# A change to a kernel

A Trainium2 kernel in raw Bass. Each change is traced through the code before it is run; then its result is given, and at the end why.

## The inputs

From the reference program:

~~~python
D_MODEL = 1024
BATCH = 1
SEQ = 512
DEPTH = 1
ATTN_HEADS = 8
ATTN_KV_HEADS = 2
ATTN_GROUP = ATTN_HEADS // ATTN_KV_HEADS
ATTN_HEAD_DIM = 64
ATTN_WIDTH = ATTN_HEADS * ATTN_HEAD_DIM
KV_WIDTH = ATTN_KV_HEADS * ATTN_HEAD_DIM
WINDOW = 128
ATTN_BLOCK = 128
HGRN_HEADS = 4
HGRN_DK = 128
HGRN_DV = 128
HGRN_WIDTH = HGRN_HEADS * HGRN_DK
HGRN_V_WIDTH = HGRN_HEADS * HGRN_DV
HGRN_CHUNK = 32
N_BRANCHES = 2
IN_WIDTH = ATTN_WIDTH + 2 * KV_WIDTH + 2 * HGRN_WIDTH + 2 * HGRN_V_WIDTH + N_BRANCHES * D_MODEL
PEER_HEADS = 8
PEER_N_KEYS = 128
PEER_N_EXPERTS = PEER_N_KEYS * PEER_N_KEYS
PEER_KEY_DIM = 128
PEER_TOPK = 16
PEER_TOKEN_BLOCK = 128
EPS = 1e-6
MASK_VALUE = -1e30
NSA_HEADS = 8
NSA_KV_GROUPS = 2
NSA_HPG = NSA_HEADS // NSA_KV_GROUPS
NSA_HEAD_DIM = 64
NSA_WIDTH = NSA_HEADS * NSA_HEAD_DIM
NSA_KV_WIDTH = NSA_KV_GROUPS * NSA_HEAD_DIM
CMP_BLOCK = 32
CMP_STRIDE = 16
CMP_HIDDEN = 128
SLC_BLOCK = 64
SLC_TOPK = 16
WINDOW_2 = 512
N_BRANCH = 3
MLA_HEADS = 8
def setup_inputs(seed=0):
    out = dict(first_inputs(seed))
    for name, value in second_inputs(seed + 1).items():
        if name != "x":
            out[name + "_2"] = value
    return out
def setup_inputs(seed=0):
    import zlib
    import numpy as np
    out = dict(_drawn_inputs(seed))
    spreads = {}
    factors = {'hgrn_lb_logits': 4.482,
     'hgrn_norm_g': 3.29,
     'norm_final_g': 2.875,
     'ada_b_2': 8.0,
     'norm_g_2': 8.0,
     'cmp_pos_2': 8.0,
     'cmp_k_w1_2': 6.258,
     'cmp_k_w2_2': 5.691,
     'q_norm_g_2': 8.0,
     'w_q_up_2': 2.933,
     'kv_norm_g_2': 8.0,
     'final_norm_g_2': 2.843}
    for name, (base, spread) in spreads.items():
        noise = np.random.default_rng([zlib.crc32(name.encode()), seed]).standard_normal(out[name].shape)
        drawn = base * np.exp(spread * noise) if base else spread * noise
        out[name] = __import__('jax').numpy.asarray(drawn.astype(out[name].dtype))
    for name, factor in factors.items():
        out[name] = (out[name] * factor).astype(out[name].dtype)
    return out
~~~

## The kernel

This version passes the check below. Parts that the changes do not touch are left out, as marked.

~~~python
from contextlib import ExitStack
import numpy as np
import concourse.bass as bass
from concourse import mybir
F32 = mybir.dt.float32
F32R = mybir.dt.float32r
BF16 = mybir.dt.bfloat16
I32 = mybir.dt.int32
U32 = mybir.dt.uint32
ALU = mybir.AluOpType
ACT = mybir.ActivationFunctionType
AX = mybir.AxisListType
P = 128
T = 512
# ... lines 15 to 20 stand in the diff
CHUNK = 32
EXP_N = 128
TOPK = 16
NCMP = 31
RING = 3
NBANK = 8
GRP = 4
VEC = {}
_at = 0
for _n, _w in (("norm_mix_g", 8), ("hgrn_norm_g", 1), ("norm_ffn_g", 8), ("norm_final_g", 8), ("lb0", 4), ("lb1", 4),
               ("ada_b", 24), ("norm_g_2", 8), ("q_norm_g", 2), ("kv_norm_g", 1), ("final_norm_g", 8), ("c", 8)):
    VEC[_n] = (_at, _w)
    _at += _w
NVEC = _at
# ... lines 35 to 44 left out
PAN = {}
# ... lines 46 to 53 left out
def program(nc, io):
    top = ExitStack()
    def sb(stack, name, shape, dt=F32):
        return stack.enter_context(nc.sbuf_tensor(name, shape, dt))
    used = set()
    def sems(stack, names):
        out = [stack.enter_context(nc.semaphore(n)) for n in names.split()]
        used.update(s.num for s in out)
        return out
    def recycle():
# ... lines 64 to 66 left out
        with nc.Block() as block:
            @block.sync
            def _(sp):
                for lo, hi in zip(starts, ends):
                    sp.sem_clear(range(lo, hi + 1))
        used.clear()
    ps = top.enter_context(nc.psum_tensor("ps", [P, 8, 512], F32))
    xT = sb(top, "xT", [P, KD, T])
    acts = ExitStack()
    act_hi, act_lo = (acts.enter_context(nc.sbuf_tensor(n, [P, KD, T], F32R, side="right")) for n in ("act_hi", "act_lo"))
    cf = sb(top, "cf", [P, NCST])
    cb = sb(top, "cb", [P, NCSB], BF16)
    vecs = sb(top, "vecs", [P, NVEC])
    mod = sb(top, "mod", [P, 24])
    gain2 = sb(top, "gain2", [P, KD])
    def cst(name):
        a, w = CST[name]
        return cf[:, a:a + w]
    def vec(name, k=0):
        a = VEC[name][0] + k
        return vecs[:, a:a + 1]
# ... lines 88 to 90 left out
    class Chain:
        def __init__(self, eng, sem):
            self.eng, self.sem, self.n = eng, sem, 0
        def __call__(self, ins):
            self.n += 1
            ins.then_inc(self.sem, 1)
            self.eng.wait_ge(self.sem, self.n)
    u_rows = nc.dram_tensor("u_rows", [EXP_N * EXP_N, D], F32, kind="Internal").ap()
    class Turner:
        def __init__(self):
            self.loaded = [top.enter_context(nc.semaphore(f"tn_loaded{k}")) for k in range(3)]
            self.stored = [top.enter_context(nc.semaphore(f"tn_stored{k}")) for k in range(3)]
            self.turned = top.enter_context(nc.semaphore("tn_turned"))
# ... lines 104 to 109 left out
        def load(self, sp):
            j, n = self.n_load, len(self.src) * self.unit
            if j - self.first >= n:
                sp.wait_ge(self.turned, j - n + self.unit)
            k = (j - self.first) // self.unit % len(self.src)
            sp.dma_start(self.src[k], io["u"][j:j + self.unit].rearrange("j p k e -> p j k e")).then_inc(self.loaded[k], 16)
            self.n_load += self.unit
# ... lines 117 to 119 left out
        def after(self, sp):
# ... lines 121 to 124 left out
            for q in range(4):
                sp.dma_start(rows[:, q * 256:(q + 1) * 256].rearrange("(b l) d -> l b d", l=32),
                             self.dst[k][32 * q:32 * q + 32].rearrange("l j b k d -> l (j b) (k d)")).then_inc(self.stored[k], 16)
# ... lines 128 to 131 left out
        def drain(self, sp):
            for k in range(3):
                if self.stores[k]:
                    sp.wait_ge(self.stored[k], 64 * self.stores[k])
        def turn(self, v):
            unit, x = divmod(self.n_turn - self.first, self.unit)
            a, b = unit % len(self.src), unit % len(self.dst)
            if x == 0:
                self.loads[a] += 1
                v.wait_ge(self.loaded[a], 16 * self.loads[a])
                if self.filled[b]:
                    v.wait_ge(self.stored[b], 64 * self.filled[b])
                self.filled[b] += 1
            nc.vector.transpose(self.dst[b][:, x], self.src[a][:, x].rearrange("p k (b l) -> p b k l", b=4)).then_inc(self.turned, 1)
            self.n_turn += 1
    turner = Turner()
    with ExitStack() as st:
        (loaded,) = sems(st, "const_loaded")
        block = st.enter_context(nc.Block())
        @block.sync
        def _(sp):
            sp.dma_start(xT[:], io["x"]).then_inc(loaded, 16)
            sp.dma_start(vecs[:], io["vecs"]).then_inc(loaded, 16)
            sp.dma_start(cf[:], io["cf"]).then_inc(loaded, 16)
            sp.dma_start(cb[:].bitcast(mybir.dt.uint16), io["cb"]).then_inc(loaded, 16)
            sp.wait_ge(loaded, 64)
    class Weights:
        def __init__(self, st, name, first):
            self.first, self.begun = first, False
            self.raw = sb(st, name + "_raw", [P, RING, KD, P])
            self.hi = sb(st, name + "_whi", [P, 2, KD, P], F32R)
            self.lo = sb(st, name + "_wlo", [P, 2, KD, P], F32R)
            self.hi_ready, self.lo_ready = sems(st, f"{name}_hi_ready {name}_lo_ready")
            self.loaded = sems(st, " ".join(f"{name}_loaded{i}" for i in range(RING)))
        def load(self, sp, i):
            sp.dma_start(self.raw[:, i % RING], io["panels"][self.first + i]).then_inc(self.loaded[i % RING], 16)
        def make_hi(self, act, i):
            act.wait_ge(self.loaded[i % RING], 16 * (i // RING + 1))
            nc.scalar.activation(self.hi[:, i % 2], self.raw[:, i % RING], ACT.Copy).then_inc(self.hi_ready, 1)
        def make_lo(self, pool, i):
# ... lines 172 to 188 stand in the diff
                def _(sp):
                    if ahead is not None:
                        ahead.begun = True
                        for i in range(RING):
                            ahead.load(sp, i)
                    if store is not None:
                        for k in range(kt):
                            sp.wait_ge(y_ready, k + 1)
                            sp.dma_start(store[:, k], dst[:, k]).then_inc(stored, 16)
# ... lines 198 to 212 stand in the diff
                        nc.scalar.activation(both(dst_hi[:, k]), normed(k), ACT.Copy).then_inc(hi_ready, 1)
# ... lines 214 to 228 stand in the diff
                        if k % 2 == 0:
                            v.wait_ge(lo_pool, k // 2)
                        else:
                            make_lo(k - 2)
                            v.wait_ge(lo_dve, (k - 1) // 2)
                    out = normed(k) if dst is None else dst[:, k]
                    ins = nc.vector.scalar_tensor_tensor(out=out, in0=both(src[:, k]), scalar=gain(k), in1=both(rstd[:]),
                                                         op0=ALU.mult, op1=ALU.mult)
                    if shift is not None:
                        step(ins)
                        ins = nc.vector.tensor_scalar(out, out, shift(k), None, ALU.add)
                    ins.then_inc(y_ready, 1)
                if dst is None:
                    v.wait_ge(hi_ready, kt)
                    make_lo(kt - 1)
            if dst is None:
                @block.gpsimd
                def _(pool):
                    if ahead is not None:
                        for i in range(2):
                            ahead.make_lo(pool, i)
                    for k in range(0, kt, 2):
                        pool.wait_ge(hi_ready, k + 1)
                        nc.gpsimd.tensor_tensor(both(dst_lo[:, k]), normed(k), both(dst_hi[:, k]).bitcast(F32),
                                                ALU.subtract).then_inc(lo_pool, 1)
    def panel_stage(name, first, specs, side_load=None, weights=None):
# ... lines 255 to 263 left out
        with ExitStack() as st:
            weights = weights or Weights(st, name, first)
            whi, wlo, hi_ready, lo_ready = weights.hi, weights.lo, weights.hi_ready, weights.lo_ready
            bank_ready, evac_act, evac_dve, dve, actc = sems(
# ... lines 268 to 280 left out
            def _(sp):
                sides = [p for u, p in enumerate(panel_of) if specs[u]["kind"] == "U"][turner.unit - 1::turner.unit]
                for i in range(n):
                    if i >= RING:
                        sp.wait_ge(lo_ready, i - RING + 1)
# ... lines 286 to 308 left out
            def _(pool):
                for i in range(2 if weights.begun else 0, n):
                    weights.make_lo(pool, i)
            @block.vector
            def _(v):
                chain = Chain(v, dve)
                for u, s in enumerate(specs):
                    if s["on"] == "dve":
                        evac(v, u, chain)
                    if s["kind"] == "U":
                        turner.turn(v)
            @block.tensor
            def _(pe):
                for u, s in enumerate(specs):
# ... lines 323 to 333 left out
                    pe.wait_ge(hi_ready, i + 1)
# ... lines 335 to 350 left out
    def attention_stage(name, jobs, units, chunks=NT, turns=0):
# ... lines 352 to 354 left out
        with ExitStack() as st:
# ... lines 356 to 360 left out
            scores_ready, negmax_ready, exp_ready, prob_ready, turned, copied, pv_done, unit_out, dve, sinkexp = sems(
# ... lines 362 to 369 left out
                def _(sp):
                    turner.fill(sp)
                    for x in range(turns):
                        turner.after(sp)
            @block.tensor
            def _(pe):
# ... lines 376 to 386 left out
                for i in range(n + 4):
                    if i < n:
# ... lines 389 to 392 left out
                        bias = job["bias"]
# ... lines 394 to 414 left out
            def _(v):
# ... lines 416 to 427 left out
                done = 0
                for j in range(n + 4):
                    if j < n:
# ... lines 431 to 437 left out
                            chain(nc.vector.tensor_scalar(m[:, 1:2], m[:, 0:1], job["scale"], job["sink"], ALU.mult, ALU.max))
                            nc.vector.tensor_scalar(m[:, 1:2], m[:, 1:2], -1.0, None, ALU.mult).then_inc(negmax_ready, 1)
                        else:
                            nc.vector.tensor_scalar(m[:, 1:2], m[:, 0:1], -job["scale"], None, ALU.mult).then_inc(negmax_ready, 1)
# ... lines 442 to 450 left out
            def _(act):
# ... lines 452 to 462 left out
                for j in range(n + 2):
                    if j < n:
# ... lines 465 to 471 left out
                        ins = nc.scalar.activation(prob[:, j % NPB, 0:job["n"]], ps[:, score_banks[j % NS], 0:job["n"]], ACT.Exp,
                                                   bias=nm, scale=job["scale"], accum_out=r[:, 0:1])
# ... lines 474 to 501 left out
    def emit(name, on, pe, evac, after, *pre):
        return dict(kind="X", name=name, on=on, pe=pe, evac=evac, after=after, pre=pre)
    def with_turns(panels, flip, func=ACT.Copy):
        out, turns = [], []
        for i, (name, dst) in enumerate(panels):
# ... lines 507 to 509 left out
            def turn(bank, buf=buf):
# ... lines 511 to 535 left out
    def running_sum(_, chain):
        src, dst = bA, bB
        for s in (1, 2, 4, 8, 16):
# ... lines 539 to 542 left out
            src, dst = dst, src
# ... lines 544 to 553 left out
    def own(name, on, evac, *pre):
        return dict(kind="N", name=name, on=on, evac=evac, pre=pre)
    specs = [own("lb logits", "dve", lower_logits),
             own("lb exps", "act", lambda _, c: nc.scalar.activation(lbx[:, 1:3], lbx[:, 1:3], ACT.Exp), "lb logits"),
             own("lb", "dve", lower_bound, "lb exps")]
# ... lines 559 to 592 left out
            def _(sp):
                turner.drain(sp)
# ... lines 595 to 598 left out
    with ExitStack() as st:
        sinks = sb(st, "sinks", [P, HEADS])
        (sk,) = sems(st, "sinks_loaded")
        with nc.Block() as block:
            @block.sync
            def _(sp):
                sp.dma_start(sinks[:], io["sinks"].partition_broadcast(P)).then_inc(sk, 16)
                sp.wait_ge(sk, 16)
# ... lines 607 to 609 left out
        for g, h in enumerate(order):
            base, i = 64 * (h // 4), h % 4
            for b in range(NT):
# ... lines 613 to 616 left out
                jobs.append(dict(scores=[(qT[rows, i, b * P:(b + 1) * P], kT[rows, k0:k0 + nk], 0, nk)], n=nk,
                                 scale=0.125, bias=[(cb[:, a0:a0 + nk], 0, nk)], gate=None, sink=sinks[:, h:h + 1],
                                 group=g, query=b, chunk0=2 - nk // P))
        def window_pv():
            def pv(g, bank, pt):
# ... lines 622 to 624 left out
                for b in range(NT):
                    for c in ((1,) if b == 0 else (0, 1)):
                        kt = b - 1 + c
# ... lines 628 to 632 left out
            def f(bank, chain):
                chain(nc.vector.tensor_copy(yat[:], bank))
                chain(nc.vector.tensor_copy(y_hi[:, i], yat[:]))
                return nc.vector.tensor_tensor(y_lo[:, i], yat[:], y_hi[:, i].bitcast(F32), ALU.subtract)
# ... lines 637 to 647 left out
    with ExitStack() as st:
# ... lines 649 to 653 left out
        S = dict(zip(names, sems(st, " ".join("hg_" + x for x in names))))
        block = st.enter_context(nc.Block())
        @block.sync
        def _(sp):
            for x in range(T_HG):
                turner.after(sp)
            turner.drain(sp)
        @block.scalar
        def _(act):
            for t in range(NT):
                act.wait_ge(S["turned"], t + 1)
                nc.scalar.activation(tok[:, :, t], ps[:, t % 2].rearrange("p (h d) -> p h d", h=HG), ACT.Copy).then_inc(S["tokc"], 1)
            for t in range(NT):
                act.wait_ge(S["o"], t + 1)
                nc.scalar.activation(hf[:, :, t * P:(t + 1) * P], ps[:, 6 + t % 2].rearrange("p (h s) -> p h s", h=HG),
                                     ACT.Copy).then_inc(S["oe"], 1)
# ... lines 670 to 739 left out
                if c < NC_ - 1:
                    ds(c)
                if c % 4 == 1 and c // 4 + 1 < NT:
                    amat(c // 4 + 1)
                if c % 4 == 3:
                    out(c // 4)
    with ExitStack() as st:
        yt = sb(st, "yt", [P, 2, T])
        rt = sb(st, "rt", [P, 2, T])
        sq = sb(st, "sq", [P, HG, T])
        names = ("sq mean root r y hi lo dve").split()
        S = dict(zip(names, sems(st, " ".join("hn_" + x for x in names))))
        block = st.enter_context(nc.Block())
        @block.scalar
        def _(act):
            nc.scalar.activation(sq[:], hf[:], ACT.Square).then_inc(S["sq"], 1)
            for h in range(HG):
# ... lines 757 to 763 stand in the diff
        @block.tensor
        def _(pe):
            pe.wait_ge(S["sq"], 1)
            for h in range(HG):
                nc.tensor.matmul(ps[:, h], cst("mean128"), sq[:, h], start=True, stop=True).then_inc(S["mean"], 1)
        @block.vector
        def _(v):
# ... lines 771 to 777 stand in the diff
            for h in range(HG):
                v.wait_ge(S["hi"], h + 1)
                nc.vector.tensor_tensor(y_lo[:, 4 + h], hg[:, h], y_hi[:, 4 + h].bitcast(F32), ALU.subtract).then_inc(S["lo"], 1)
    b1h.close()
    if io["stop"] == "hgrn":
        return
    with ExitStack() as st:
        ga = sb(st, "ga", [P, 2, T])
        gh = sb(st, "gh", [P, 2, T])
        part = sb(st, "part", [P, 2, T])
        m_hi = sb(st, "m_hi", [P, KD, T], F32R)
        m_lo = sb(st, "m_lo", [P, KD, T], F32R)
        specs = []
# ... lines 791 to 793 left out
            def f(bank, chain):
                chain(nc.vector.tensor_tensor(gh[:, m % 2], bank, gh[:, m % 2], ALU.mult))
                chain(nc.vector.tensor_tensor(part[:, m % 2], part[:, m % 2], gh[:, m % 2], ALU.add))
                chain(nc.vector.tensor_copy(m_hi[:, m], part[:, m % 2]))
                return nc.vector.tensor_tensor(m_lo[:, m], part[:, m % 2], m_hi[:, m].bitcast(F32), ALU.subtract)
# ... lines 799 to 806 left out
        for m in range(KD):
            specs.append(dict(kind="T", src=(m_hi, m_lo, ALLK), on="dve", after=[31],
                              evac=lambda bank, chain, m=m: nc.vector.tensor_tensor(xT[:, m], bank, xT[:, m], ALU.add)))
# ... lines 810 to 815 left out
            def _(sp):
                turner.drain(sp)
# ... lines 818 to 825 left out
    ND = 2
# ... lines 827 to 836 left out
    def top16(chain, n, src, values, where, rest):
        width = src(0).shape[-1]
        for half in range(2):
# ... lines 840 to 845 left out
            if half == 0:
                for r in range(n):
                    ins = nc.vector.match_replace(rest[:, r, 0:width], values(r)[:, s], src(r), -3.0e38)
                src = lambda r: rest[:, r, 0:width]
                chain(ins)
        return ins
    with ExitStack() as stq:
# ... lines 853 to 856 left out
        (keys_loaded,) = sems(stq, "keys_loaded")
        def scores(i):
            def f(bank):
                if i == 0:
                    nc.tensor.wait_ge(keys_loaded, 16)
                for t in range(NT):
                    mm = nc.tensor.matmul(bank[:, t * P:(t + 1) * P], q_ring[:, i % NQ, t * P:(t + 1) * P], keys[:, i],
                                          start=True, stop=True)
                return mm
# ... lines 866 to 871 left out
            def _(sp):
                sp.dma_start(keys[:], io["keys"]).then_inc(keys_loaded, 16)
        weights = Weights(stq, "pq", PAN["peerq"])
        norm_stage("n2", xT, KD, cst("mean1024"), lambda k: vec("norm_ffn_g", k), dst_hi=act_hi, dst_lo=act_lo, ahead=weights, keep=rows_n2)
        specs = []
# ... lines 877 to 892 left out
            def _(sp):
                turner.drain(sp)
    acts.close()
    gates = io["gates"]
    with ExitStack() as st:
# ... lines 898 to 986 left out
        S = dict(zip(names.split(), sems(st, " ".join("gx_" + x for x in names.split()))))
        stored = sems(st, "gx_stored0 gx_stored1")
        ada_loaded = sems(st, "gx_ada_loaded0 gx_ada_loaded1")
        u_landed = sems(st, " ".join(f"gx_u_landed{k}" for k in range(NU)))
        v_landed = sems(st, " ".join(f"gx_v_landed{k}" for k in range(NV)))
        ud_landed = sems(st, " ".join(f"gx_ud_landed{k}" for k in range(RJ)))
        vd_landed = sems(st, " ".join(f"gx_vd_landed{k}" for k in range(RJ)))
        gj_landed = sems(st, " ".join(f"gx_gj_landed{k}" for k in range(2)))
        block = st.enter_context(nc.Block())
# ... lines 996 to 1060 left out
        def _(v):
            step = Chain(v, S["dve"])
# ... lines 1063 to 1093 left out
            def finish(x):
# ... lines 1095 to 1100 left out
                for a in range(2):
                    dst = turn_in[:, a, t] if t < ND else ptile[:, x % 2, a]
# ... lines 1103 to 1142 left out
            def dot(n):
# ... lines 1144 to 1151 left out
                nc.vector.tensor_tensor_reduce(out=junk[:, n % 2], in0=u_slot[n % NU], in1=hrows[:, n // NPICK], scale=1.0, scalar=0.0,
                                               op0=ALU.mult, op1=ALU.add, accum_out=dots[:, g % 2, x:x + 1]).then_inc(S["dot"], 1)
# ... lines 1154 to 1160 left out
            def add_row(n):
# ... lines 1162 to 1168 left out
                else:
                    v.wait_ge(S["pv"], n)
                    nc.vector.scalar_tensor_tensor(out=out, in0=row, scalar=by, in1=out, op0=ALU.mult, op1=ALU.add).then_inc(S["pv"], 1)
            def add(x):
                t = (ND, 0, 1, ND + 1)[x]
                v.wait_ge(S["oturn"], x + 1)
                for c in range(2):
                    dst = xT[:, 4 * c:4 * c + 4, t * P:(t + 1) * P]
# ... lines 1177 to 1194 left out
        def _(act):
# ... lines 1196 to 1206 left out
            nc.scalar.activation(c_act[:], vecs[:, a:a + KD], ACT.Silu).then_inc(S["c_act"], 1)
            for g in range(6):
# ... lines 1209 to 1211 left out
                nc.scalar.activation(ada_row[:, g % 2], ps[0:1, 2 + g % 2], ACT.Copy).then_inc(S["ada_copied"], 1)
# ... lines 1213 to 1225 left out
            for n in range(NSTEP):
                act.wait_ge(S["built"], n + 1)
                s = n // PER
                if n % PER == 0 and s >= 2:
                    act.wait_ge(stored[s % 2], 16 * (s // 2))
                nc.scalar.activation(stage[:, s % 2, :, n % PER * TB:(n % PER + 1) * TB],
                                     ps[:, 2 + n % 2].rearrange("p (t c) -> p c t", t=TB), ACT.Copy).then_inc(S["copied"], 1)
# ... lines 1233 to 1248 left out
        def _(pe):
# ... lines 1250 to 1273 left out
            def turn(a, src):
# ... lines 1275 to 1277 left out
            def turn_out(x):
# ... lines 1279 to 1287 left out
                src = out_ab[:, t] if t < ND else acc[:, t - ND]
# ... lines 1289 to 1315 left out
            turn(2, lambda t: gate[:, t].rearrange("p h k -> p (h k)")).then_inc(S["turned"], 1)
# ... lines 1317 to 1332 left out
                if j == PERT + 6:
                    turn_out(0)
            for x in range(1, NT):
                turn_out(x)
    pr.close()
    recycle()
    if io["stop"] == "peer":
        return
# ... lines 1341 to 1348 stand in the diff
    zz = sb(b2, "zz", [P, KD, T])
    cq = sb(b2, "cq", [P, 2, T])
    ckv = sb(b2, "ckv", [P, 1, T])
    tabs = sb(b2, "tabs", [P, 4, T])
    kcr = sb(b2, "kcr", [P, 32])
    vcr = sb(b2, "vcr", [P, 2, 64])
    pcT = sb(b2, "pcT", [P, 2, T])
    with ExitStack() as st:
        posi = sb(st, "posi", [P, T], I32)
        ang = sb(st, "ang", [P, 2, T])
        turn = sb(st, "turn", [P, 2, T])
        tmp = sb(st, "rope_tmp", [P, 2, T])
        flip = sb(st, "flip", [P, 3, T])
        w1 = sb(st, "w1", [P, 2, 16, P])
        w2 = sb(st, "w2", [P, 2, 64])
        cpos = sb(st, "cpos", [P, 16])
        kb = sb(st, "kb", [P, 2, 16, 2, NCMP])
        hid = sb(st, "hid", [P, 2, 2, 32])
        ktmp = sb(st, "ktmp", [P, 32])
# ... lines 1368 to 1373 stand in the diff
            sp.dma_start(w2[:], io["w2"]).then_inc(cmp_loaded, 16)
            sp.dma_start(w1[:], io["w1"]).then_inc(cmp_loaded, 16)
        TWO_PI = 2 * np.pi
        C1 = 6.28125
        C2 = float(np.float32(np.round((TWO_PI - C1) * 2.0 ** 21) / 2.0 ** 21))
        C3 = float(np.float32(TWO_PI - C1 - C2))
        MAGIC = 1.5 * 2.0 ** 23
        LIM = 3.1415925
# ... lines 1382 to 1400 left out
            def f(bank, chain):
                nc.vector.tensor_tensor(tmp[rows, slot], bank[rows], tabs[rows, k], ALU.mult)
                chain(nc.vector.tensor_tensor(x, x, tabs[rows, k + 1], ALU.mult))
                return nc.vector.tensor_tensor(x, x, tmp[rows, slot], ALU.add)
# ... lines 1405 to 1448 left out
            def f(bank):
                c0 = CSB["cmp_bias"][0] + q * 256
                r = slice(64 * g, 64 * g + 64)
                for h in range(4):
                    nc.tensor.matmul(bank[:, h * 32:h * 32 + 32], q2[r, h, q * P:(q + 1) * P], kcr[r],
                                     start=h == 0, stop=False, skip_group_check=True)
                return nc.tensor.matmul(bank[:, 0:128], identb, cb[:, c0:c0 + 128], start=False, stop=True, skip_group_check=True)
            return f
        def cmp_less_max(q, g):
            def f(bank, chain):
                s4 = bank[:, 0:128].rearrange("p (h k) -> p h k", h=4)
                top = stat[:, q, 0, 4 * g:4 * g + 4]
                chain(nc.vector.tensor_reduce(top, s4, AX.X, ALU.max))
                return nc.vector.tensor_tensor(sc[:, q, 4 * g:4 * g + 4], s4, top.unsqueeze(2).broadcast_to([P, 4, 32]), ALU.subtract)
# ... lines 1463 to 1473 left out
            def f(bank):
                for q in range(NT):
                    mm = nc.tensor.transpose(bank[:, q * P:(q + 1) * P], sc[:, q, 4 * g:4 * g + 4].rearrange("p h k -> p (h k)"), ident)
                return mm
            return f
        def latent_mean(sq, mean):
            def f(bank):
                for k, x in enumerate(sq):
                    mm = nc.tensor.matmul(bank, cst(mean), x, start=k == 0, stop=k == len(sq) - 1)
                return mm
            return f
        def latent_out(x, tiles, root, gain):
            def f(_, chain):
                chain(nc.vector.reciprocal(root, root))
                for k in range(tiles):
                    ins = nc.vector.scalar_tensor_tensor(out=x[:, k], in0=x[:, k], scalar=vec(gain, k), in1=root, op0=ALU.mult, op1=ALU.mult)
                return ins
            return f
        def root_of(dst):
            return lambda bank, c: nc.scalar.activation(dst, bank, ACT.Sqrt, bias=cst("eps"))
        rope_kr = slice(64, 96)
        specs = [own("clear", "dve", lambda _, c: nc.vector.memset(hid[:], 0.0)),
                 use("T", "dve", v_copy(kc2[:]), name="kc"), use("T", "dve", v_copy(vc2[:]), name="vc"),
                 own("angles 64", "dve", angles("inv64"))]
        specs += [use("T", "act", a_copy(q2[:, i]), name=f"q {i}") for i in range(2)]
        specs += [own("sin64", "act", sines(0), "angles 64"),
                  emit("kb", "dve", exchanged(kc2), blocks(0, kc2), ["kc"], "kc"), emit("vb", "dve", exchanged(vc2), blocks(1, vc2), ["vc"], "vc"),
                  own("angles 32", "dve", angles("inv32"), "sin64")]
        specs += [use("T", "act", a_copy(q2[:, i]), name=f"q {i}") for i in range(2, 4)]
        specs += [emit("hidden", "act", first_layer, hidden, ["kb", "vb"], "clear")]
        specs += [use("T", "dve", v_copy(ks2[:]), name="ks"), rope_use("q0", q2[:, 0], "q 0", 0), rope_use("q1", q2[:, 1], "q 1", 1)]
        specs += [own("sin32", "act", sines(2), "angles 32")]
        specs += [use("T", "dve", v_copy(kw2[:]), name="kw"), rope_use("q2", q2[:, 2], "q 2", 0), rope_use("q3", q2[:, 3], "q 3", 1)]
        specs += [emit("cmp keys", "dve", cmp_keys, lambda bank, c: nc.vector.tensor_copy(kcr[:], bank[:, 0:32]), ["hidden"]),
                  emit("cmp values", "dve", cmp_values, lambda bank, c: nc.vector.tensor_copy(vcr[:].rearrange("p g d -> p (g d)"), bank[:, 0:128]),
                       ["hidden"])]
        specs += [use("T", "dve", v_copy(kr2[:]), name="kr"), rope_use("ks", ks2[:], "ks", 0),
                  emit("rope cmp", "dve", lambda bank: nc.tensor.matmul(bank[:, 0:32], cst("rot64"), kcr[:], start=True, stop=True),
                       rope_cmp, ["cmp keys"], "cmp keys", "sin64")]
        (gate_logits,), gate_turn = with_turns([("gate logits", glt[:])], flip[:, 2:3], ACT.Sigmoid)
        (turn_vs, turn_vw, ready_vs), ready_vw = with_turns([("vs", vs2[:]), ("vw", vw2[:])], flip)
        specs += [gate_logits, rope_use("kw", kw2[:], "kw", 1)]
        def scores_of(q):
            return [emit(f"cmp scores {q}{g}", "dve", cmp_scores(q, g), cmp_less_max(q, g), ["rope cmp", "rope q3"]) for g in range(2)]
        specs += [use("T", "dve", v_copy(cq[:, 0]), name="cq 0"), gate_turn] + scores_of(0)
        specs += [use("T", "dve", v_copy(cq[:, 1]), name="cq 1")] + scores_of(1)
# ... lines 1520 to 1525 stand in the diff
                  own("cmp normed", "dve", cmp_normed, "cmp exp", "turn gate logits"),
                  own("squares", "act", lambda _, c: nc.scalar.activation(ang[:], cq[:], ACT.Square), "cq 1"),
                  own("square", "act", lambda _, c: nc.scalar.activation(turn[:, 0], ckv[:, 0], ACT.Square), "ckv")]
        specs += [use("T", "act", a_func(zz[:, 0], ACT.Silu)), ready_vw]
        specs += [use("T", "act", a_func(zz[:, 1], ACT.Silu)),
                  emit("cq root", "act", latent_mean([ang[:, 0], ang[:, 1]], "mean256"), root_of(turn[:, 1]), ["squares"]),
                  emit("ckv root", "act", latent_mean([turn[:, 0]], "mean128"), root_of(tmp[:, 1]), ["square"], "rope kw"),
                  own("cq normed", "dve", latent_out(cq, 2, turn[:, 1], "q_norm_g"), "cq root"),
                  own("ckv normed", "dve", latent_out(ckv, 1, tmp[:, 1], "kv_norm_g"), "ckv root")]
        specs += [emit(f"cmp turned {g}", "act", cmp_turn(g), lambda bank, c, g=g: nc.scalar.activation(pcT[:, g], bank, ACT.Copy), ["cmp normed"])
# ... lines 1536 to 1543 stand in the diff
        return
    qm = sb(b2, "qm", [P, HEADS, T])
    km = sb(b2, "km", [P, HEADS, T])
    vm = sb(b2, "vm", [P, NT, 512])
    with ExitStack() as st:
        qup = sb(st, "qup", [P, 2, 768])
        kvup = sb(st, "kvup", [P, 2, 512])
        tmp = sb(st, "mla_tmp", [P, 2, T])
        ld, dve, qp, qe, kp, ke, rt, ap, vp, ve, kc_ = sems(st, "m_ld m_dve m_qp m_qe m_kp m_ke m_rt m_ap m_vp m_ve m_kc")
        with nc.Block() as block:
            @block.sync
            def _(sp):
                sp.dma_start(qup[:], io["qup"]).then_inc(ld, 16)
                sp.dma_start(kvup[:], io["kvup"]).then_inc(ld, 16)
            @block.gpsimd
            def _(pool):
                for h in range(HEADS):
                    nc.gpsimd.tensor_copy(km[64:96, h], kr2[64:96]).then_inc(kc_, 1)
            @block.tensor
            def _(pe):
                pe.wait_ge(ld, 32)
                def rotate(h):
# ... lines 1566 to 1568 left out
                    nc.tensor.matmul(ps[64:96, 6 + h % 2], cst("rot32")[64:96], qm[64:96, h], start=True, stop=True).then_inc(rt, 1)
                for h in range(HEADS):
# ... lines 1571 to 1577 left out
                    nc.tensor.matmul(ps[0:64, 2 + h % 2], kvup[:, 0, h * 64:h * 64 + 64], ckv[:, 0], start=True, stop=True).then_inc(kp, 1)
# ... lines 1579 to 1581 left out
                for t in range(NT):
                    if t >= 2:
                        pe.wait_ge(ve, t - 1)
                    nc.tensor.matmul(ps[:, 4 + t % 2], ckv[:, 0, t * P:(t + 1) * P], kvup[:, 1], start=True, stop=True).then_inc(vp, 1)
            @block.scalar
            def _(act):
                for h in range(HEADS):
                    act.wait_ge(qp, h + 1)
                    nc.scalar.activation(qm[0:96, h], ps[0:96, h % 2], ACT.Copy).then_inc(qe, 1)
                    act.wait_ge(kp, h + 1)
                    nc.scalar.activation(km[0:64, h], ps[0:64, 2 + h % 2], ACT.Copy).then_inc(ke, 1)
                for t in range(NT):
                    act.wait_ge(vp, t + 1)
                    nc.scalar.activation(vm[:, t], ps[:, 4 + t % 2], ACT.Copy).then_inc(ve, 1)
            @block.vector
            def _(v):
                step = Chain(v, dve)
                r = slice(64, 96)
                for h in range(HEADS):
                    v.wait_ge(rt, h + 1)
                    nc.vector.tensor_tensor(tmp[r, h % 2], ps[r, 6 + h % 2], tabs[r, 2], ALU.mult)
                    step(nc.vector.tensor_tensor(qm[r, h], qm[r, h], tabs[r, 3], ALU.mult))
                    nc.vector.tensor_tensor(qm[r, h], qm[r, h], tmp[r, h % 2], ALU.add).then_inc(ap, 1)
# ... lines 1605 to 1607 left out
    def causal_job(lhs, rhs, q, scale, gate, group):
        nk = (q + 1) * P
        return dict(scores=[(lhs[..., q * P:(q + 1) * P], rhs[..., 0:nk], 0, nk)], n=nk, scale=scale,
                    bias=[(causal, q * P, nk)], gate=gate, sink=None, group=group, query=q, chunk0=0)
# ... lines 1612 to 1615 left out
        def f(bank, chain):
            chain(nc.vector.tensor_tensor(zz[:, u], bank, zz[:, u], ALU.mult))
            chain(nc.vector.tensor_copy(act_hi[:, u], zz[:, u]))
            return nc.vector.tensor_tensor(act_lo[:, u], zz[:, u], act_hi[:, u].bitcast(F32), ALU.subtract)
        return f
    def nsa_pv(i):
        def f(g, bank, pt):
            half, br = (g % 4) // 2, g % 2
            rows = slice(64 * half, 64 * half + 64)
            vals = branches[br][2]
            out = []
            if br == 0:
                r = slice(32 * i, 32 * i + 32)
                out.append((vcr[r, half], pcT[r, half], bank[rows], True, False))
            return out + causal_pv(vals[:, :, 64 * half:64 * half + 64], rows, bank, pt, False, br == 1)
# ... lines 1631 to 1650 left out
    panel_stage("o2", PAN["out2"], [
        dict(kind="T", src=act_src, on="dve",
             evac=lambda bank, chain, m=m: nc.vector.scalar_tensor_tensor(
# ... lines 1654 to 1657 left out
def host_constants():
# ... lines 1659 to 1702 left out
    bias = np.where(mask > 0, 0, NEG)
# ... lines 1704 to 1710 left out
def lay_out(a):
# ... lines 1712 to 1716 left out
    part = [w[:, o[i]:o[i + 1]] for i in range(9)]
# ... lines 1718 to 1726 left out
    part = [w[:, o[i]:o[i + 1]] for i in range(13)]
# ... lines 1728 to 1735 left out
    vecs = np.zeros((P, NVEC), np.float32)
# ... lines 1737 to 1777 left out
~~~

## The check

Each version is built for the chip and then run in the instruction-level simulator with its race detector on. The run must end, and the outputs must be finite and agree with the reference within bounds. A version can fail by a data race, a semaphore race, a deadlock, NaN or inf, wrong values, a read of memory that it has not written, or a refusal by the build. The simulator fills memory that was never written with NaN and refuses most reads of bytes that still belong to an earlier tile.

## Change 1, to the kernel above

~~~diff
--- before.py
+++ after.py
@@ -15,6 +15,7 @@
 NT = T // P
 D = 1024
 KD = D // P
+EPS = 1e-6
 HEADS = 8
 NEG = -1e30
 HG = 4
@@ -172,17 +173,23 @@
             pool.wait_ge(self.hi_ready, i + 1)
             nc.gpsimd.tensor_tensor(self.lo[:, i % 2], self.raw[:, i % RING], self.hi[:, i % 2].bitcast(F32),
                                     ALU.subtract).then_inc(self.lo_ready, 1)
+    SEED = ACT.Abs_reciprocal_sqrt
+    def root(step, out, mean, seed, tmp):
+        step(nc.vector.scalar_tensor_tensor(out=tmp, in0=mean, scalar=EPS, in1=seed, op0=ALU.add, op1=ALU.mult))
+        step(nc.vector.scalar_tensor_tensor(out=tmp, in0=tmp, scalar=-0.5, in1=seed, op0=ALU.mult, op1=ALU.mult))
+        step(nc.vector.scalar_tensor_tensor(out=out, in0=tmp, scalar=1.5, in1=seed, op0=ALU.add, op1=ALU.mult))
     def norm_stage(name, src, kt, mean, gain, shift=None, dst_hi=None, dst_lo=None, dst=None, ahead=None, store=None, keep=None):
         with ExitStack() as st:
-            sq = sb(st, name + "_sq", [P, 2, T])
+            sq = sb(st, name + "_sq", [P, 4, T])
             y = sb(st, name + "_y", [P, 2, T])
             rstd = sb(st, name + "_rstd", [P, T])
+            seed = sb(st, name + "_seed", [P, T])
             def normed(k):
                 return y[:, k % 2] if keep is None else keep[:, :, k]
             def both(x):
                 return x if keep is None else x.rearrange("p (a t) -> p a t", a=2)
-            sq_ready, sum_step, root_ready, y_ready, hi_ready, lo_pool, lo_dve, dve, stored = sems(
-                st, " ".join(name + s for s in ("_sq_ready", "_sum_step", "_root", "_y", "_hi", "_lo_pool", "_lo_dve", "_dve", "_stored")))
+            sq_act, sq_dve, sum_step, seeded, y_ready, hi_ready, lo_pool, lo_dve, dve, stored = sems(
+                st, " ".join(name + s for s in ("_sq_act", "_sq_dve", "_sum_step", "_seeded", "_y", "_hi", "_lo_pool", "_lo_dve", "_dve", "_stored")))
             block = st.enter_context(nc.Block())
             if ahead is not None or store is not None:
                 @block.sync
@@ -198,15 +205,15 @@
                         sp.wait_ge(stored, 16 * kt)
             @block.scalar
             def _(act):
-                for k in range(kt):
-                    if k >= 2:
-                        act.wait_ge(sum_step, k - 1)
-                    nc.scalar.activation(sq[:, k % 2], src[:, k], ACT.Square).then_inc(sq_ready, 1)
+                for k in range(0, kt, 2):
+                    if k >= 4:
+                        act.wait_ge(sum_step, k - 3)
+                    nc.scalar.activation(sq[:, k % 4], src[:, k], ACT.Square).then_inc(sq_act, 1)
                 if ahead is not None:
                     for i in range(2):
                         ahead.make_hi(act, i)
                 act.wait_ge(sum_step, kt)
-                nc.scalar.activation(rstd[:], ps[:, 0], ACT.Sqrt, bias=cst("eps")).then_inc(root_ready, 1)
+                nc.scalar.activation(seed[:], ps[:, 0], SEED, bias=cst("eps")).then_inc(seeded, 1)
                 if dst is None:
                     for k in range(kt):
                         act.wait_ge(y_ready, k + 1)
@@ -214,15 +221,20 @@
             @block.tensor
             def _(pe):
                 for k in range(kt):
-                    pe.wait_ge(sq_ready, k + 1)
-                    nc.tensor.matmul(ps[:, 0], mean, sq[:, k % 2], start=k == 0, stop=k == kt - 1).then_inc(sum_step, 1)
+                    pe.wait_ge((sq_act, sq_dve)[k % 2], k // 2 + 1)
+                    nc.tensor.matmul(ps[:, 0], mean, sq[:, k % 4], start=k == 0, stop=k == kt - 1).then_inc(sum_step, 1)
             @block.vector
             def _(v):
                 step = Chain(v, dve)
                 def make_lo(k):
                     nc.vector.tensor_tensor(both(dst_lo[:, k]), normed(k), both(dst_hi[:, k]).bitcast(F32), ALU.subtract).then_inc(lo_dve, 1)
-                v.wait_ge(root_ready, 1)
-                step(nc.vector.reciprocal(rstd[:], rstd[:]))
+                for k in range(1, kt, 2):
+                    if k >= 4:
+                        v.wait_ge(sum_step, k - 3)
+                    nc.vector.tensor_tensor(sq[:, k % 4], src[:, k], src[:, k], ALU.mult).then_inc(sq_dve, 1)
+                v.wait_ge(sum_step, kt)
+                v.wait_ge(seeded, 1)
+                root(step, rstd[:], ps[:, 0], seed[:], y[:, 0])
                 for k in range(kt):
                     if dst is None and k >= 2:
                         v.wait_ge(hi_ready, k - 1)
@@ -757,7 +769,7 @@
                 act.wait_ge(S["mean"], h + 1)
                 if h >= 2:
                     act.wait_ge(S["y"], h - 1)
-                nc.scalar.activation(rt[:, h % 2], ps[:, h], ACT.Sqrt, bias=cst("eps")).then_inc(S["root"], 1)
+                nc.scalar.activation(rt[:, h % 2], ps[:, h], SEED, bias=cst("eps")).then_inc(S["root"], 1)
             for h in range(HG):
                 act.wait_ge(S["y"], h + 1)
                 nc.scalar.activation(y_hi[:, 4 + h], hg[:, h], ACT.Copy).then_inc(S["hi"], 1)
@@ -771,7 +783,7 @@
             step = Chain(v, S["dve"])
             for h in range(HG):
                 v.wait_ge(S["root"], h + 1)
-                step(nc.vector.reciprocal(rt[:, h % 2], rt[:, h % 2]))
+                root(step, rt[:, h % 2], ps[:, h], rt[:, h % 2], yt[:, h % 2])
                 step(nc.vector.scalar_tensor_tensor(out=yt[:, h % 2], in0=hf[:, h], scalar=vec("hgrn_norm_g"),
                                                     in1=rt[:, h % 2], op0=ALU.mult, op1=ALU.mult))
                 nc.vector.tensor_tensor(hg[:, h], hg[:, h], yt[:, h % 2], ALU.mult).then_inc(S["y"], 1)
@@ -1341,8 +1353,8 @@
     act_hi = sb(top, "act_hi2", [P, KD, T], F32R)
     act_lo = sb(top, "act_lo2", [P, KD, T], F32R)
     act_src = (act_hi, act_lo, ALLK)
-    norm_stage("nf", xT, KD, cst("mean1024"), lambda k: vec("norm_final_g", k), dst=xT)
     b2 = ExitStack()
+    rstd_f = sb(b2, "rstd_f", [P, T])
     q2 = sb(b2, "q2", [P, 4, T])
     kc2, vc2, ks2, kw2, kr2 = (sb(b2, n, [P, T]) for n in ("kc2", "vc2", "ks2", "kw2", "kr2"))
     vs2, vw2, glt = (sb(b2, n, [P, NT, P]) for n in ("vs2", "vw2", "glt"))
@@ -1368,6 +1380,83 @@
         sc = sb(st, "sc", [P, NT, 8, 32])
         stat = sb(st, "stat", [P, NT, 4, 8])
         pos_loaded, cmp_loaded = sems(st, "pos_loaded cmp_loaded")
+        def two_norms(ahead):
+            with ExitStack() as sn:
+                sq, y, part, rstd, seed = (ang, turn), tmp, flip[:, 0], flip[:, 1], flip[:, 2]
+                gain_f = vecs[:, VEC["norm_final_g"][0]:VEC["norm_final_g"][0] + KD]
+                gain = sb(sn, "n3_gain", [P, KD])
+                sq_x, sq_xg, sum_x, sum_xg, seeded, parted, y_ready, hi_ready, lo_pool, lo_dve, dve = sems(
+                    sn, " ".join("n3_" + s for s in "sq_x sq_xg sum_x sum_xg seeded parted y hi lo_pool lo_dve dve".split()))
+                block = sn.enter_context(nc.Block())
+                @block.sync
+                def _(sp):
+                    ahead.begun = True
+                    for i in range(RING):
+                        ahead.load(sp, i)
+                @block.scalar
+                def _(act):
+                    for k in range(KD):
+                        if k >= 2:
+                            act.wait_ge(sum_xg, k - 1)
+                        nc.scalar.activation(sq[1][:, k % 2], xT[:, k], ACT.Square, scale=gain_f[:, k:k + 1]).then_inc(sq_xg, 1)
+                    act.wait_ge(sum_x, KD)
+                    nc.scalar.activation(seed, ps[:, 0], SEED, bias=cst("eps")).then_inc(seeded, 1)
+                    for i in range(2):
+                        ahead.make_hi(act, i)
+                    act.wait_ge(parted, 1)
+                    nc.scalar.activation(seed, part, SEED, bias=cst("eps")).then_inc(seeded, 1)
+                    for k in range(KD):
+                        act.wait_ge(y_ready, k + 1)
+                        nc.scalar.activation(act_hi[:, k], y[:, k % 2], ACT.Copy).then_inc(hi_ready, 1)
+                @block.tensor
+                def _(pe):
+                    for k in range(KD):
+                        for a, ready, done in ((0, sq_x, sum_x), (1, sq_xg, sum_xg)):
+                            pe.wait_ge(ready, k + 1)
+                            nc.tensor.matmul(ps[:, a], cst("mean1024"), sq[a][:, k % 2], start=k == 0, stop=k == KD - 1).then_inc(done, 1)
+                @block.vector
+                def _(v):
+                    step = Chain(v, dve)
+                    def make_lo(k):
+                        nc.vector.tensor_tensor(act_lo[:, k], y[:, k % 2], act_hi[:, k].bitcast(F32), ALU.subtract).then_inc(lo_dve, 1)
+                    for k in range(KD):
+                        if k >= 2:
+                            v.wait_ge(sum_x, k - 1)
+                        nc.vector.tensor_tensor(sq[0][:, k % 2], xT[:, k], xT[:, k], ALU.mult).then_inc(sq_x, 1)
+                    nc.vector.tensor_tensor(gain[:], gain2[:], gain_f, ALU.mult)
+                    v.wait_ge(seeded, 1)
+                    root(step, rstd_f[:], ps[:, 0], seed, part)
+                    v.wait_ge(sum_xg, KD)
+                    step(nc.vector.tensor_tensor(part, ps[:, 1], rstd_f[:], ALU.mult))
+                    nc.vector.tensor_tensor(part, part, rstd_f[:], ALU.mult).then_inc(parted, 1)
+                    v.wait_ge(seeded, 2)
+                    root(step, rstd, part, seed, y[:, 0])
+                    step(nc.vector.tensor_tensor(rstd, rstd, rstd_f[:], ALU.mult))
+                    for k in range(KD):
+                        if k >= 2:
+                            v.wait_ge(hi_ready, k - 1)
+                            if k % 2 == 0:
+                                v.wait_ge(lo_pool, k // 2)
+                            else:
+                                make_lo(k - 2)
+                                v.wait_ge(lo_dve, (k - 1) // 2)
+                        step(nc.vector.scalar_tensor_tensor(out=y[:, k % 2], in0=xT[:, k], scalar=gain[:, k:k + 1], in1=rstd,
+                                                            op0=ALU.mult, op1=ALU.mult))
+                        nc.vector.tensor_scalar(y[:, k % 2], y[:, k % 2], mod[:, k:k + 1], None, ALU.add).then_inc(y_ready, 1)
+                    v.wait_ge(hi_ready, KD)
+                    make_lo(KD - 1)
+                @block.gpsimd
+                def _(pool):
+                    for i in range(2):
+                        ahead.make_lo(pool, i)
+                    for k in range(0, KD, 2):
+                        pool.wait_ge(hi_ready, k + 1)
+                        nc.gpsimd.tensor_tensor(act_lo[:, k], y[:, k % 2], act_hi[:, k].bitcast(F32), ALU.subtract).then_inc(lo_pool, 1)
+        def normed_x(_, chain):
+            for k in range(KD):
+                ins = nc.vector.scalar_tensor_tensor(out=xT[:, k], in0=xT[:, k], scalar=vec("norm_final_g", k), in1=rstd_f[:],
+                                                     op0=ALU.mult, op1=ALU.mult)
+            return ins
         def side_load(sp):
             sp.dma_start(posi[:], io["pos"].partition_broadcast(P)).then_inc(pos_loaded, 16)
             sp.dma_start(cpos[:], io["cpos"]).then_inc(cmp_loaded, 16)
@@ -1520,6 +1609,7 @@
         specs += [use("T", "dve", v_copy(ckv[:, 0]), name="ckv")] + scores_of(2)
         specs += [emit("rope kr", "dve", lambda bank: nc.tensor.matmul(bank[rope_kr], cst("rot32")[rope_kr], kr2[rope_kr], start=True, stop=True),
                        rotated(kr2[rope_kr], rope_kr, 2, 0), ["kr"], "sin32", "kr")]
+        specs += [own("x normed", "dve", normed_x)]
         specs += [turn_vs] + scores_of(3)
         specs += [turn_vw, ready_vs,
                   own("cmp exp", "act", lambda _, c: nc.scalar.activation(sc[:], sc[:], ACT.Exp, scale=0.125), "cmp scores 31"),
@@ -1536,8 +1626,7 @@
                   for g in range(2)]
         specs += [use("T", "act", a_func(zz[:, i], ACT.Silu)) for i in range(2, 8)]
         weights = Weights(st, "in2", PAN["kc"])
-        norm_stage("n3", xT, KD, cst("mean1024"), lambda k: gain2[:, k:k + 1], shift=lambda k: mod[:, k:k + 1],
-                   dst_hi=act_hi, dst_lo=act_lo, ahead=weights)
+        two_norms(weights)
         panel_stage("in2", PAN["kc"], specs, side_load=side_load, weights=weights)
     recycle()
     if io["stop"] == "cmp":
~~~

### Trace

1. Hunks in order.
- A module constant `EPS = 1e-6` is added.
- `SEED` and `root(step, out, mean, seed, tmp)` are added: three chained DVE operations.
- In `norm_stage`, `sq` grows from 2 to 4 slots, `seed` is added (2 KiB per partition), and `sq_act`, `sq_dve`, `seeded` replace `sq_ready`, `root_ready`. Even squares stay on ACT, and odd squares move to DVE.
- In the same stage, `root` replaces Sqrt plus reciprocal, reads `ps[:, 0]` and uses `y[:, 0]` as scratch.
- In the HGRN norm, `SEED` goes into `rt[:, h % 2]`, then `root` reads `ps[:, h]` with scratch `yt[:, h % 2]`.
- Stage `nf` is removed, and `rstd_f` (2 KiB) is placed in `b2`.
- `two_norms` is added over `ang`, `turn`, `tmp`, `flip`, banks 0 and 1, `gain` (32 bytes) and eleven semaphores. `normed_x` is also added.
- A spec `own("x normed", "dve", normed_x)` is inserted, and `two_norms(weights)` replaces stage `n3`.

2. `root` arithmetic. With m the mean and s the seed, the lines give tmp = (m+EPS)·s, then tmp = −0.5·tmp·s, then out = (tmp+1.5)·s. This is s·(1.5 − 0.5(m+eps)s²), the Newton step for 1/sqrt. Each operation is inside `step`, so its completion is awaited before the next. Only `mean` is in PSUM and `seed` is in SBUF, so at most one tensor input comes from PSUM, as the Trainium skill's PSUM page requires. The aliases `tmp`/`tmp` and `out`/`seed` have identical patterns on both sides.

3. Is the seed function legal and good enough? `ACT.Abs_reciprocal_sqrt` takes `ps` and the bias `cst("eps")`, as Sqrt did. The Trainium skill's ScalarE page warns about `Rsqrt` and `Reciprocal`, and does not say anything of this member. Inputs are non-negative, so the absolute value changes nothing, and a relative seed error e becomes about 1.5e² after the step. Whether the builder and simulator carry the function is not shown in the printed lines, so a residual risk remains.

4. `norm_stage` squares, kt = 8. ACT runs k = 0, 2, 4, 6 into slots 0, 2, 0, 2. At k = 4 `act.wait_ge(sum_step, k - 3)` waits for 1, so matmul 0 has read slot 0. At k = 6 it waits for 3, so matmul 2 has read slot 2. DVE runs k = 1, 3, 5, 7: k = 5 waits for 2 (matmul 1, slot 1) and k = 7 waits for 4 (matmul 3, slot 3). PE waits for `sq_act` 1, 2, 3, 4 at even k and `sq_dve` 1, 2, 3, 4 at odd k. Every semaphore has one producing engine. Nothing circular appears: matmuls 0 to 3 need only squares that wait for nothing.

5. Bank 0 in `norm_stage`: can ACT and DVE read together? ACT reads `ps[:, 0]` for `seed` and increments `seeded` on completion. DVE does `v.wait_ge(sum_step, kt)` and `v.wait_ge(seeded, 1)` before `root`. The matmuls are finished and the ACT read is finished, so no collision. Scratch `y[:, 0]` has its last read inside the chain before the k = 0 output writes it. With `keep` set, `y` is otherwise unused. In-place `dst` is safe too, since `sum_step` = kt means all squares have read the source.

6. HGRN norm, h = 0..3. ACT writes `rt[:, 0]` and increments `root` to 1; DVE then reads bank 0. ACT may be on bank 1 and PE on banks 1 to 3 at that time: different banks. For h = 2 ACT waits for `y` ≥ 1, which DVE raises after its last use of `rt[:, 0]`. DVE's read of `ps[:, h]` follows the matmul through `mean`, then ACT, then `root`. Scratch `yt[:, 0]` at h = 2 was last read by the `hg` multiply of h = 0; chained operations of h = 1 lie between on the same strict FIFO queue.

7. `two_norms`, first half. DVE writes `sq[0] = ang`, ACT writes `sq[1] = turn` with scale `gain_f[:, k:k+1]`, a per-partition operand that ScalarE takes. DVE at k = 2 waits for `sum_x` 1 and at k = 7 for 6; ACT does the same on `sum_xg`. The previous occupant of slot k%2 is k−2, whose matmul is count k−1, so the counts match. PE alternates bank 0 and bank 1, and each accumulation group is alone in its bank. Both queues advance without needing a later step of the other.

8. Bank and seed order. ACT waits for `sum_x` 8, reads bank 0, writes `flip[:, 2]`, and `seeded` = 1. DVE's `root(step, rstd_f[:], ps[:, 0], seed, part)` follows that. PE may still run the last matmul in bank 1, a different bank. DVE reads bank 1 only after `sum_xg` = 8. `parted` is raised after the second multiply, and ACT overwrites `seed` after it; DVE's reads of the old seed were chained earlier. DVE then waits for `seeded` 2, and ACT is the only producer of that count.

9. `gain` is written by an unchained `tensor_tensor` and read as a pointer scalar later. Is it stale? The Trainium skill's VectorE page warns that the DRAIN does not protect such a read, and that a semaphore or one intervening operation does. Here seven chained operations, each with a wait, follow the write before the first `gain[:, k:k + 1]` read. The first chained one is in `root`, queued after the write on a FIFO engine. This closes.

10. The algebra. With g = `gain_f`, the first norm gives x·g·r, where r = `rstd_f`. Its mean square is r²·mean((xg)²): bank 1 multiplied twice by `rstd_f`. The second root gets that plus eps, and is then multiplied by `rstd_f`. The output is x·(`gain2`·g)·rstd + `mod`, the same as norm after norm. The `scale` inside Square multiplies before squaring, giving (g x)². Values agree.

11. Output loop. k = 0 and 1 need no wait. k = 2 waits for `hi_ready` 1 and `lo_pool` 1, so pool k = 0 has read `y[:, 0]`. k = 3 waits for `hi_ready` 2, issues `make_lo(1)`, and waits for `lo_dve` 1. k = 7 waits for `hi_ready` 6 and `lo_dve` 3. After it come `hi_ready` 8 and `make_lo(7)`; pool covers 0, 2, 4, 6. All eight `act_lo` tiles are written. The scaled output is chained before the in-place shift.

12. The weights handover. `ahead.begun = True`, three loads, two `make_hi` and two `make_lo` match what `norm_stage` did with `ahead`, and `panel_stage` resumes with `range(2 if weights.begun else 0, n)`. Pool's wait on `weights.hi_ready` is met by ACT before ACT waits for `parted`; no cycle.

13. Who needs normalised `xT`? `two_norms` reads raw `xT`, and its block closes before `panel_stage`. `normed_x` then writes all eight tiles from `rstd_f`, which persists in `b2`. The in2 panels read `act_src`, not `xT`. The operations of `normed_x` touch disjoint tiles, so they need no chain among themselves. The returned last instruction gets the stage's increment, and FIFO completion covers the first seven. The new spec is kind "N", like existing own specs, and visible dependencies in that stage use names, so its insertion shifts no printed index.

14. Reuse of `ang`, `turn`, `tmp`, `flip`: panel specs write them only after the block. `side_load` runs inside `panel_stage` into `posi`, `cpos`, `w1`, `w2`, not into these buffers. Inside `two_norms` every one is written before it is read.

15. Space and semaphores. `norm_stage` grows by 4096 + 2048 bytes; `two_norms` needs 32 bytes where `n3` took 10,240; `rstd_f` adds 2048 for all of `b2`. Totals cannot be formed because buffers of several stages are left out. Each `norm_stage` uses one more semaphore, while `nf` and `n3` together used 18 and are replaced by 11. No printed line shows an exhausted limit.

16. Weighing. No ordering or value fault follows from the printed lines. The riskiest new access is DVE's read of `ps[:, 0]` after ACT's, closed by `v.wait_ge(seeded, 1)`. Remaining doubt lies in acceptance of the seed function and in unseen space totals. The forecast is that the version passes.

Verdict before the run: it passes the check (chance of passing: 82 in 100).

### Result

The version passed the check. It also gave the right result on a Trainium2 chip.

## Why change 1 passed

A near version was refused by the build:

~~~text
AssertionError: ran out of SBUF while allocating tensor n3_y (dt.float32[128, 2, 512]); need 4096B, have 2144B (base=227200, top=229344)
  line 1838, in build: program(nc, io)
  line 1609, in program: two_norms(weights)
  line 1372, in two_norms: y = sb(sn, "n3_y", [P, 2, T])
  line 58, in sb: return stack.enter_context(nc.sbuf_tensor(name, shape, dt))
~~~

From that version to this one (the hunks that bear on the fault; 13 others are left out):

~~~diff
--- before.py
+++ after.py
@@ -1369,11 +1383,9 @@
         def two_norms(ahead):
             with ExitStack() as sn:
-                sq = sb(sn, "n3_sq", [P, 2, 2, T])
-                y = sb(sn, "n3_y", [P, 2, T])
-                rstd, part = sb(sn, "n3_rstd", [P, T]), sb(sn, "n3_part", [P, T])
+                sq, y, part, rstd, seed = (ang, turn), tmp, flip[:, 0], flip[:, 1], flip[:, 2]
                 gain_f = vecs[:, VEC["norm_final_g"][0]:VEC["norm_final_g"][0] + KD]
                 gain = sb(sn, "n3_gain", [P, KD])
-                sq_x, sq_xg, sum_x, sum_xg, y_ready, hi_ready, lo_pool, lo_dve, dve = sems(
-                    sn, " ".join("n3_" + s for s in "sq_x sq_xg sum_x sum_xg y hi lo_pool lo_dve dve".split()))
+                sq_x, sq_xg, sum_x, sum_xg, seeded, parted, y_ready, hi_ready, lo_pool, lo_dve, dve = sems(
+                    sn, " ".join("n3_" + s for s in "sq_x sq_xg sum_x sum_xg seeded parted y hi lo_pool lo_dve dve".split()))
                 block = sn.enter_context(nc.Block())
                 @block.sync
~~~

The point that decides is SBUF space inside `two_norms`. The stage runs while `b2`, `w1`, `kb`, `ang`, `turn`, `tmp`, `flip` and the `Weights` buffers are all held.

The near version allocated `n3_sq` as `[P, 2, 2, T]` (8192 bytes per partition), `n3_y` (4096), and `n3_rstd` and `n3_part` (2048 each). The message says `n3_y` needs 4096B and only 2144B remain up to top=229344. With the 32-byte gain, those buffers come to 16416 bytes. About 10336 were free before `n3_sq`, so roughly 6080 were missing.

This version keeps only `gain`, and takes the rest by `sq, y, part, rstd, seed = (ang, turn), tmp, flip[:, 0], flip[:, 1], flip[:, 2]`. The borrowing is sound because the `nc.Block()` in `two_norms` closes before `panel_stage` runs the specs that write those tensors, and each slice is written before it is read.

The rule that decides is the builder's capacity limit, taken from the message. The borrowed tensors are live anyway, so they cost nothing more.

Inside the stage, `v.wait_ge(seeded, 1)` and `v.wait_ge(seeded, 2)` put ACT's seed before DVE's use. The first wait also keeps both engines from reading bank 0 at once. Removing those waits was not run.

The trace in hindsight. The forecast was right. Steps 7, 8 and 11 carried the ordering, and step 14 carried the buffer reuse.

Step 9 is false where it says "seven chained operations": between the `gain` write and its first read stand eight (three in the first `root`, one on `part`, three in the second `root`, one on `rstd`). The hazard closes all the same.

Step 15 left the space total open because of left-out lines, and did not credit the borrowing from `ang`, `turn`, `tmp` and `flip` as what avoids 18432 bytes of new buffers (the near version's 16384 and 2048 for `seed`). The result settles that the space suffices. It also settles the doubt in step 3: `Abs_reciprocal_sqrt` is accepted, and its refined seed is accurate enough in the simulator and on the chip.

To carry over. When a fused stage is moved into a scope that already holds large buffers, add up its private tensors against the remaining bytes. Where it borrows the scope's tensors instead, check that their other users are ordered before or after its use (here they start only after its block closes) and that each slice is written before it is read.
